# A change to a kernel

A Trainium2 kernel in raw Bass. Each change is traced through the code before it is run; then its result is given, and at the end why.

## The inputs

From the reference program:

~~~python
D_MODEL = 1024
BATCH = 1
SEQ = 1024
DEPTH = 1
DEC_BATCH = 8
DEC_SEQ = 4
PAST_LEN = 8192
PAGE_SIZE = 128
HGRN_KD = 128
HGRN_HEADS = D_MODEL // HGRN_KD
HGRN_VD = D_MODEL // HGRN_HEADS
HGRN_K = HGRN_HEADS * HGRN_KD
HGRN_V = HGRN_HEADS * HGRN_VD
CHUNK = 16
CONV_DIM = D_MODEL
CONV_WIDTH = 31
D_FF = -(-8 * D_MODEL // (3 * 256)) * 256
EPS = 1e-6
IN_SIZES = (HGRN_K, HGRN_K, HGRN_V, HGRN_V, CONV_DIM, CONV_DIM, D_MODEL, D_MODEL)
IN_COLS = sum(IN_SIZES)
IN_SPLITS = tuple(int(s) for s in np.cumsum(IN_SIZES)[:-1])
kernel_name = "hgrn2_conformer_gated_hybrid_step"
_drawn_inputs = setup_inputs
def setup_inputs(seed: int = 0) -> dict:
    key = jax.random.key(seed)
    ks = jax.random.split(key, 24)
    f32 = jnp.float32
    nrm = lambda k, shape, s: jax.random.normal(k, shape, f32) * s
    d = D_MODEL
    return {
        "x_prompt": nrm(ks[0], (BATCH, SEQ, d), 1.0),
        "x_sample": nrm(ks[1], (DEC_BATCH, DEC_SEQ, d), 1.0),
        "state_hgrn": nrm(ks[2], (DEPTH, DEC_BATCH, HGRN_HEADS, HGRN_KD, HGRN_VD), 0.5),
        "state_conv": nrm(ks[3], (DEPTH, DEC_BATCH, CONV_WIDTH - 1, CONV_DIM), 0.5),
        "c_prompt": nrm(ks[4], (BATCH, d), 1.0),
        "c_sample": nrm(ks[5], (DEC_BATCH, d), 1.0),
        "w_ada": nrm(ks[6], (DEPTH, d, 6 * d), 0.5 * d ** -0.5),
        "b_ada": nrm(ks[7], (DEPTH, 6 * d), 0.02),
        "norm_mix_w": 1.0 + nrm(ks[8], (DEPTH, d), 0.02),
        "w_in": nrm(ks[9], (DEPTH, d, IN_COLS), d ** -0.5),
        "b_in": nrm(ks[10], (DEPTH, IN_COLS), 0.02),
        "lb_logits": nrm(ks[11], (DEPTH + 1, HGRN_K), 1.0),
        "hgrn_norm_w": 1.0 + nrm(ks[12], (DEPTH, HGRN_V), 0.02),
        "conv_dw_w": nrm(ks[13], (DEPTH, CONV_WIDTH, CONV_DIM), CONV_WIDTH ** -0.5),
        "conv_dw_b": nrm(ks[14], (DEPTH, CONV_DIM), 0.02),
        "conv_ln_w": 1.0 + nrm(ks[15], (DEPTH, CONV_DIM), 0.02),
        "conv_ln_b": nrm(ks[16], (DEPTH, CONV_DIM), 0.02),
        "w_out": nrm(ks[17], (DEPTH, HGRN_V + CONV_DIM, d), (HGRN_V + CONV_DIM) ** -0.5),
        "norm_ffn_w": 1.0 + nrm(ks[18], (DEPTH, d), 0.02),
        "w_ffn_in": nrm(ks[19], (DEPTH, d, 2 * D_FF), d ** -0.5),
        "w_ffn_out": nrm(ks[20], (DEPTH, D_FF, d), D_FF ** -0.5),
        "norm_final_w": 1.0 + nrm(ks[21], (d,), 0.02),
    }
def setup_inputs(seed=0):
    import zlib
    import numpy as np
    out = dict(_drawn_inputs(seed))
    spreads = {}
    factors = {'norm_mix_w': 2.902,
     'hgrn_norm_w': 8.0,
     'conv_dw_b': 8.0,
     'conv_ln_w': 8.0,
     'conv_ln_b': 8.0,
     'norm_ffn_w': 8.0,
     'norm_final_w': 2.747}
    for name, (base, spread) in spreads.items():
        noise = np.random.default_rng([zlib.crc32(name.encode()), seed]).standard_normal(out[name].shape)
        drawn = base * np.exp(spread * noise) if base else spread * noise
        out[name] = __import__('jax').numpy.asarray(drawn.astype(out[name].dtype))
    for name, factor in factors.items():
        out[name] = (out[name] * factor).astype(out[name].dtype)
    return out
~~~

## The kernel

This version passes the check below. Parts that the changes do not touch are left out, as marked.

~~~python
import itertools
from contextlib import ExitStack
import concourse.bass as bass
from concourse import mybir
F32, F32R, I32 = mybir.dt.float32, mybir.dt.float32r, mybir.dt.int32
ACT = mybir.ActivationFunctionType
ALU = mybir.AluOpType
ds = bass.ds
P = 128
D = 1024
NJ = D // P
TP = 1024
NS, LS = 8, 4
TS = NS * LS
T = TP + TS
G, GW = 3, T // 3
NC = TP // P
LV = 7
# ... lines 19 to 22 left out
US = HIST + LS
FF = 2816
NF = FF // P
NSEQ = 1 + NS
EPS = 1e-6
SQ, SF, SV, SOG, SA, SB, SGA, SGB = range(8)
ORDER = (SB, SA, SV, SQ, SF, SOG, SGA)
NT = len(ORDER)
SH1, SC1, G1, SH2, SC2, G2 = range(6)
NADA = 4
V_BIN, V_MIX, V_HN, V_DWB, V_LNW, V_LNB, V_FFN, V_FIN = 0, 64, 72, 80, 88, 96, 104, 112
# ... lines 34 to 36 left out
V_DW = NVA + NVB
NDW = TAPS * NJ
NVEC = V_DW + NDW
N_VT0, N_VT1, N_MISC, N_DG, N_LV = range(5)
(N_SATT, N_KT0, N_KT1, N_KTS, N_KV0, N_KV1, N_O0, N_O1, N_OS, N_KVS0, N_KVS1, N_OT0, N_OT1, N_OT2) = range(11, 25)
NFILL = 25
BAND, LVB = 32, 5
SLOTS = 4
N_ADA1 = N_LV + 4
ADA_AT = {N_MISC: 0, N_SATT: 1}
ADA_BACK = {N_ADA1: 0, N_KTS: 1}
ACT_FILLS = (N_VT0, N_VT1, N_KT0, N_KT1, N_O0, N_O1, N_OS)
ADA_COL, BACK_COL = 384, 368
NREADY = LV + 2
# ... lines 51 to 55 left out
REC7 = NFILL * (NJ - 1)
LAST = ([("rec", n) for n in range(N_LV)] + [("mu", n) for n in range(3)] + [("rec", n) for n in range(N_LV, N_KV0)]
        + [("lnss", 0), ("rec", N_KV0), ("rec", N_KV1), ("lnr", 0), ("rec", N_O0), ("rec", N_O1), ("lnr", 1),
           ("rec", N_OS), ("lnr", 2)] + [("rec", n) for n in range(N_KVS0, NFILL)])
# ... lines 60 to 66 left out
ZT = NT * NJ
# ... lines 68 to 76 left out
KH = NJ // 2
# ... lines 78 to 102 left out
HIST_SLOT = 2 * SLOTS
# ... lines 104 to 113 left out
class Idx:
    def __init__(self, n, i=None, per=0):
        assert per % 2 == 0
        self.n, self.i, self.per = n, i, per
    def __add__(self, m):
        return Idx(self.n + m, self.i, self.per)
    @property
    def v(self):
        return self.n if self.i is None else self.i * self.per + self.n
    @property
    def half(self):
        return self.n // 2 if self.i is None else self.i * (self.per // 2) + self.n // 2
    @property
    def par(self):
        return self.n % 2
def wait(eng, sem, value):
    if isinstance(value, int) and value <= 0:
        return
    eng.wait_ge(sem, value)
def fill_in_slot(s):
    if s == N_OT0:
        return None
    n = s - (s > N_OT0)
    return n if n < NFILL else None
def heads(eng, body, end):
    for h in range(2):
        body(Idx(h), Idx(NT * h), Idx(NFILL * (h - 1)), h >= 1)
        end()
    with eng.Fori(1, NJ // 2) as i:
        for h in range(2):
            body(Idx(h, i, 2), Idx(NT * h, i, 2 * NT), Idx(NFILL * (h - 1), i, 2 * NFILL), True)
            end()
def wait_apart(eng, met, sem, value):
    if isinstance(value, int):
        wait(eng, sem, value)
        return
    value = eng.to_reg(value)
    eng.wait_ge(*met)
    eng.wait_ge(sem, value)
class Steps:
    def __init__(self, eng, chain, met):
        self.eng, self.chain, self.n, self.last, self.met = eng, chain, 0, None, met
    def do(self, ins):
        ins.then_inc(self.chain, 1)
        self.n += 1
        self.last = (self.chain, self.n)
    def tell(self, ins, sem, value):
        ins.then_inc(sem, 1)
        self.last = (sem, value)
    def settle(self):
        if self.last:
            self.eng.wait_ge(*self.last)
    def settle_apart(self):
        if self.last:
            wait_apart(self.eng, self.met, *self.last)
    def restart(self):
        self.settle_apart()
        if self.n:
            self.eng.sem_clear(self.chain)
        self.n, self.last = 0, None
def program(nc, x_prompt, x_sample, state_hgrn, state_conv, c_prompt, c_sample, w_ada, b_ada, norm_mix_w, w_in, b_in,
# ... lines 175 to 184 left out
    def at(name, shape, dt, offset):
        return nc.alloc_sbuf_tensor_at(name, shape, dt, offset=offset)
# ... lines 187 to 225 left out
    ident, ones = d("ident", [P, P]), d("ones", [P, 1])
# ... lines 227 to 231 left out
    vtok, ktok = r("vtok", [P, NC, P]), r("ktok", [P, NC, P])
    S, S0 = r("S", [P, NC, P]), r("S0", [P, NS, P])
# ... lines 234 to 237 left out
    q, v = r("q", [P, T]), r("v", [P, T])
    tot = r("tot", [P, T])
    up, us = r("up", [P, UT]), r("us", [P, NS, US])
    O, gate = r("O", [P, T]), r("gate", [P, T])
    aw = [r("aw0", [P, 8, P])]
    att_s = r("att_s", [TS, TS])
    vtok_s, ktok_s = r("vtok_s", [2 * TS, P]), r("ktok_s", [2 * TS, P])
    urow = r("urow", [HIST + TS, P])
    smask, bmask = r("smask", [TS, 3, TS], I32), r("bmask", [2 * TS, NS // 2])
    masks = d("masks", [P, LVB, BAND // 2], I32)
    same = d("same", [P, BAND], I32)
    attc = d("attc", [P, NC, BAND])
    arow = r("arow", [P, P])
    otok, otok_s = low_place("otok", [P, NC, P]), low_place("otok_s", [P, 2, P])
    osq = low_place("osq", [P, NC + 2, P])
    oss, ors = low_place("oss", [P, NC + 2]), low_place("ors", [P, NC + 2])
    eps = low_place("eps", [P, 1])
    mhalf = low_place("mhalf", [P, NC + 1])
    h2buf = low_place("h2buf", [P, GW])
    aw.append(at("aw1", [P, 8, P], F32, low_place.where["osq"]))
    wdiag = at("wdiag", [P, NJ, P], F32, low_place.where["otok"])
    acols = at("acols", [P, 2, 2, P], F32, low_place.where["otok"])
    vblk = at("vblk", [2 * TS, NS // 2, P], F32, r.where["ktok"])
    mbuf = [at(f"mbuf{i}", [P, GW], F32, low_place.where["otok"] + i * GW * 4) for i in range(MBUF)]
    assert MBUF * GW * 4 <= (2 * NC + 4) * P * 4
    t4_at = [low_place.where["otok"] + i * GW * 4 for i in range(MBUF)] + [low_place.where["h2buf"]]
    t4_hi = [at(f"t4_hi{i}", [P, GW], F32R, t4_at[i]) for i in range(KH)]
    t4_lo = [at(f"t4_lo{i}", [P, GW], F32R, t4_at[KH + i]) for i in range(KH)]
    t4_sum = [at(f"t4_sum{i}", [P, GW], F32, t4_at[KH + i]) for i in range(KH)]
    t_dif, t_sum = at("t_dif", [P, NJ, T], F32, A1), at("t_sum", [P, NJ, T], F32, A2)
    act2_hi, act2_lo = at("act2_hi", [P, NF, GW], F32R, A1), at("act2_lo", [P, NF, GW], F32R, A2)
    act2_raw = at("act2_raw", [P, NF, GW], F32, A2)
# ... lines 270 to 272 left out
    in_ysum = d.where["ysum"] + GW * 4
    def quarter(name, offset, dt):
        return at(name, [P, KH, P], dt, offset)
# ... lines 276 to 304 left out
    Z = [ctx.enter_context(nc.psum_tensor(f"Z{i}", [P, G, 512], F32)) for i in range(2)]
    R = [ctx.enter_context(nc.psum_tensor(f"R{i}", [P, 512], F32)) for i in range(2)]
# ... lines 307 to 314 left out
    fill_done, fill_evac = sem("fill_done"), two("fill_evac")
# ... lines 316 to 322 left out
    masks_ready, att_ready = sem("masks_ready"), sem("att_ready")
# ... lines 324 to 406 left out
    def store_last(eng, c, hf):
        c0, m = CHUNKS[c]
        t0, cols = (G - 1) * GW + c0, slice(hf * 512, (hf + 1) * 512)
        n = min(m, TP - t0)
        eng.dma_start(y_prompt[0, t0:t0 + n, cols], yout(c)[0:n, cols]).then_inc(y_stored[hf], 16)
        if n < m:
            eng.dma_start(y_sample.rearrange("s t d -> (s t) d")[:, cols], yout(c)[n:m, cols]).then_inc(y_stored[hf], 16)
# ... lines 414 to 426 left out
    def done(p, pos):
# ... lines 428 to 439 left out
    def t_slices(n):
        rows, cols = ((0, 0), (KH, 0), (0, 2))[n]
        return slice(rows, rows + KH), group(cols)
    def t_raw(n):
        rows, cols = t_slices(n)
# ... lines 445 to 449 left out
    with ctx:
        block = ctx.enter_context(nc.Block())
        @block.sync
        def _(sp):
# ... lines 454 to 470 left out
            def rows(row, tile, src):
# ... lines 472 to 499 left out
            sp.dma_start(cv_sample[0, :, 0:HIST - LS, :], state_conv[0, :, LS:HIST, :]).then_inc(hist_copied, 16)
# ... lines 501 to 526 left out
            def second_ada(hh, fill):
                sp.wait_ge(fill_done, fill.v + 1)
# ... lines 529 to 545 left out
            def body(h, t0, f, rec):
                for j in range(NT):
                    first = h.i is None and h.n == 0
                    load_block(t0 + j, win_v[:, :, ds(h.v * P + ORDER[j] * D, P)]) if not (first and j < 4) else None
                    if j == (4 if first else 1):
                        if first:
                            sp.wait_ge(hist_evac, 4)
                            sp.dma_start(hist_dram.rearrange("j p w -> p j w"), ht[:, :, :]).then_inc(ht_stored, 16)
                            sp.wait_ge(ht_stored, 16)
                        wait(sp, conv_done, h.v)
                        sp.dma_start(us[:, :, 0:HIST], hist_dram[ds(h.v, 1), :, :].rearrange(
                            "o p (s w) -> (o p) s w", w=HIST)).then_inc(hist_loaded, 16)
                        if not rec:
                            load_ada(h, 0)
                    early = h.i is None and h.n < 2
                    recurrence_io(j, h + (-1) if rec else None, f,
                                  None if early else h + (-2), None if early else f + (-NFILL))
# ... lines 563 to 571 left out
            for j in range(NJ):
# ... lines 573 to 581 left out
                if j == 5:
                    sp.wait_ge(m_stored, 16 * (NJ - 1))
                    sp.wait_ge(centred, NJ)
                    sp.wait_ge(fill_done, rec7(N_KTS).n + 1)
# ... lines 586 to 598 left out
            def load_residual(n):
                g, half = divmod(n, 2)
                rows = slice(half * NJ // 2, (half + 1) * NJ // 2)
# ... lines 602 to 650 left out
            def load_quarter(p, q):
                rows = slice(0, KH) if q in ("a11", "a21") else slice(KH, NJ)
                col = p * P + (FF if q in ("a21", "a22") else 0)
                sp.dma_start(raw[p % 2][q][:, :, :], wfi_v[:, rows, col:col + P]).then_inc(raw_loaded[p % 2][q], 16)
            def reload_x2(g, j):
                cols = slice((g - 1) * GW, g * GW)
                sp.dma_start(x2[:, j, group(g)], x2_dram[j, :, cols]).then_inc(x2_back(g, j)[0], 16)
# ... lines 658 to 679 left out
            for p in range(NF):
                ahead = p + 2 < NF
                if ahead:
                    sp.wait_ge(*done(p, P_A11))
# ... lines 684 to 686 left out
                if ahead:
                    sp.wait_ge(*low_ready(p, P_A22))
                    load_quarter(p + 2, "a22")
                    sp.wait_ge(*done(p, P_S3))
                    load_quarter(p + 2, "a21")
                    sp.wait_ge(*done(p, P_A12))
                    load_quarter(p + 2, "a12")
                if p == NF - 2:
                    sp.wait_ge(*done(p, P_A12))
# ... lines 696 to 700 left out
            sp.wait_ge(*done(NF - 1, P_A12))
# ... lines 702 to 709 left out
            for n in range(1, NJ):
                for kk in range(3):
                    ffn_out_block(1, n, kk)
                    if (n, kk) == (1, 0):
                        store_hidden(NF - 1)
                        sp.wait_ge(*done(NF - 1, P_A22))
# ... lines 716 to 740 left out
        def _(pe):
            mm, transpose = nc.tensor.matmul, nc.tensor.transpose
# ... lines 743 to 843 left out
            def z_tile(b, at_slot, slots, last_tile=False):
# ... lines 845 to 847 left out
                for g in range(G):
                    cols, out = slice(g * GW, (g + 1) * GW), Z[b.par][:, g, 0:GW]
# ... lines 850 to 876 left out
            def rows_of(bank, t0, w, recips):
                for c in range(0, w, P):
                    m = min(P, w - c)
                    i = (t0 + c) // P
                    last = mm(bank[:, c:c + m], recips[0:m, i:i + 1].to_broadcast([m, P]), ident[0:m, 0:m],
                              start=True, stop=True)
                return last
            def rec_fill(n, hh, fill, of):
# ... lines 885 to 891 left out
                if n in (N_VT0, N_VT1):
                    if n == N_VT0:
                        pe.wait_ge(*zfree(Idx(NT * hh.n + ORDER.index(SV), hh.i, NT * hh.per)))
                    for c in range(4):
                        cc = c + 4 * (n - N_VT0)
                        last = tr(bank[:, c * P:(c + 1) * P], v[:, cc * P:(cc + 1) * P], P)
                elif n == N_MISC:
                    pe.wait_ge(u_ready, hh.v + 1)
                    tr(bank[0:TS, 0:P], v[:, TP:T], P)
                    mm(bank[TS:2 * TS, 0:P], v[:, TP:T], ident[:, :], start=True, stop=True)
                    last = tr(bank[0:HIST + TS, P:2 * P], up[:, TP:UT], P)
                elif n == N_DG:
                    ready(R_START)
                    for c in range(NC):
                        for p in range(0, P, BAND):
                            t = c * P + p
                            last = mm(bank[p:p + BAND, c * BAND:(c + 1) * BAND], k[:, t:t + BAND], q[:, t:t + BAND],
                                      start=True, stop=True)
                elif N_LV <= n < N_LV + LV:
                    lv = n - N_LV
                    ready(R_START if lv == 0 else R_LEVEL + lv - 1)
                    if lv < LVB:
                        w = BAND // 2
                        for c in range(NC):
                            for p in range(0, P, BAND):
                                t = c * P + p
                                last = mm(bank[p:p + BAND, c * w:(c + 1) * w], k[:, t:t + BAND],
                                          halves(qd[:, t:t + BAND], 1 << lv, 1), start=True, stop=True)
                    else:
                        b = 1 << lv
                        for c in range(NC):
                            for p in range(0, P, 2 * b):
                                t = c * P + p
                                last = mm(bank[p:p + b, c * b:(c + 1) * b], k[:, t:t + b], qd[:, t + b:t + 2 * b],
                                          start=True, stop=True)
                elif n == N_SATT:
                    ready(R_LEVEL + 1)
                    mm(bank[0:TS, 0:TS], k0s[:, :], q[:, TP:T], start=True, stop=True)
                    mm(bank[0:TS, TS:2 * TS], k0s[:, :], q0s[:, :], start=True, stop=True)
                    last = mm(bank[0:TS, 2 * TS:3 * TS], k1s[:, :], q1s[:, :], start=True, stop=True)
                elif n in (N_KT0, N_KT1):
                    ready(R_LEVEL + LV - 1)
                    for c in range(4):
                        cc = c + 4 * (n - N_KT0)
                        last = tr(bank[:, c * P:(c + 1) * P], k[:, cc * P:(cc + 1) * P], P)
                elif n == N_KTS:
                    tr(bank[0:TS, 0:P], k[:, TP:T], P)
                    last = mm(bank[TS:2 * TS, 0:P], k[:, TP:T], ident[:, :], start=True, stop=True)
                elif n in (N_KV0, N_KV1):
                    read(N_KT0 + n - N_KV0)
                    for c in range(4):
                        cc = c + 4 * (n - N_KV0)
                        last = mm(bank[:, c * P:(c + 1) * P], ktok[:, cc, :], vtok[:, cc, :], start=True, stop=True)
                elif n in (N_O0, N_O1):
                    read(N_KV0 + n - N_O0)
                    pe.wait_ge(att_ready, hh.v + 1)
                    for c in range(4):
                        cc = c + 4 * (n - N_O0)
                        out = bank[:, c * P:(c + 1) * P]
                        last = mm(out, att[:, cc, :], vtok[:, cc, :], start=True, stop=cc == 0)
                        if cc:
                            last = mm(out, qd[:, cc * P:(cc + 1) * P], S[:, cc - 1, :], start=False, stop=True)
                elif n == N_OS:
                    pe.wait_ge(s0_loaded, (hh.v + 1) * 16)
                    own = [(s, bank[s % 4 * TS:(s % 4 + 1) * TS, s // 4 * P:(s // 4 + 1) * P]) for s in range(NS)]
                    for s, out in own:
                        mm(out, qd[:, TP:T], S0[:, s, :], start=s < 4, stop=False)
                    for s, out in own:
                        last = mm(out, att_s[:, :], vtok_s[0:TS, :], start=False, stop=s >= 4)
                elif n == N_KVS0:
                    ready(R_VBLK)
                    both = bank, small(fill + 1)
                    mm(both[0][:, :], ktok_s[0:TS, :], vblk[0:TS, :, :], start=True, stop=True).then_inc(fill_done, 1)
                    last = mm(both[1][:, :], ktok_s[TS:2 * TS, :], vblk[TS:2 * TS, :, :], start=True, stop=True)
                elif n in (N_OT0, N_OT1):
                    pe.wait_ge(o_scaled, hh.v + 1)
                    for c in range(4):
                        last = tr(bank[:, c * P:(c + 1) * P], otok[:, c + 4 * (n - N_OT0), :], P)
                else:
                    for c in range(2):
                        last = tr(bank[:, c * P:(c + 1) * P], otok_s[:, c, :], P)
                if n in ADA_BACK:
                    last = mm(bank[:, BACK_COL:BACK_COL + 2 * NSEQ], arow[:, :], fold2[:, :, :], start=True, stop=True)
                if n in ADA_AT:
                    last = ada(bank, hh, ADA_AT[n])
                last.then_inc(fill_done, 1)
            def token_sums(bank, row, n):
                for c in range(0, n, P):
                    m = min(P, n - c)
                    last = mm(bank[0:m, c // P:c // P + 1], row[:, c:c + m], ones[:, :], start=True, stop=True)
                return last
            def body(h, t0, f, rec):
                first = h.i is None and h.n == 0
                at = [HIST_SLOT if first else 0]
                def slot():
                    if first and at[0] < HIST_SLOT + 4:
                        hist_turn(at[0] - HIST_SLOT)
                    n = fill_in_slot(at[0])
                    if rec and n is not None:
                        rec_fill(n, h + (-1), f + n, lambda m: f + m)
                    at[0] += 1
                for j in range(2 if first else 0, NT):
                    z_tile(t0 + j, slot, (1, 3, 5, 7))
            heads(pe, body, lambda: None)
            at = [0]
            def last_slot():
# ... lines 998 to 1019 left out
                last.then_inc(fill_done, 1)
            for j in range(NJ):
                z_tile(Idx(ZT + j), last_slot, LAST_AFTER, j == NJ - 1)
            def x2_fill(g, n):
# ... lines 1024 to 1030 left out
                last.then_inc(fill_done, 1)
# ... lines 1032 to 1040 left out
            def tail_fill(g, n):
# ... lines 1042 to 1055 left out
                last.then_inc(fill_done, 1)
# ... lines 1057 to 1172 left out
        def _(dve):
# ... lines 1174 to 1233 left out
            def prompt_low(j):
                for n, half in enumerate(HALF_PROMPT):
                    dve.wait_ge(h_hi_ready, 2 * j + n + 1)
                    ins = V.scalar_tensor_tensor(h_lo[:, j, half], hbuf[j % 3][:, half], mod[:, SH1 * NJ + j, 0:1],
# ... lines 1238 to 1268 left out
            def level_up(lv, hh):
# ... lines 1270 to 1277 left out
                if lv == 0:
                    st.settle()
                    st.do(V.tensor_copy(q1s[:, :], qd[:, TP:T]))
                    st.do(V.tensor_copy(k1s[:, :], k[:, TP:T]))
                    st.settle()
            def rec_evac(n, hh, fill):
                bank = R[fill.par]
                done = evac(fill)
# ... lines 1286 to 1289 left out
                if n == N_DG:
                    wait_apart(dve, met, fill_done, fill.v + 1)
                else:
                    dve.wait_ge(fill_done, fill.v + 1)
# ... lines 1294 to 1298 left out
                if n in ADA_AT:
                    st.do(V.tensor_copy(arow[:, :], bank[:, ADA_COL:ADA_COL + P]))
                if n == N_VT0:
                    rec_start(hh)
                elif n == N_MISC:
                    if not (hh.i is None and hh.n == 0):
                        wait(dve, u_stored, hh.v * 32)
                    st.do(V.tensor_copy(vtok_s[:, :], bank[0:2 * TS, 0:P]))
                    st.tell(V.tensor_copy(urow[:, :], bank[0:HIST + TS, P:2 * P]), *done)
                    rec_totals()
                elif n == N_DG:
                    wait_apart(dve, met, att_ready, hh.v)
                    st.settle_apart()
                    st.tell(V.copy_predicated(attc[:, :, :], same[:, :].unsqueeze(1).to_broadcast([P, NC, BAND]),
                                              bank[:, 0:NC * BAND].rearrange("p (c n) -> p c n", c=NC)), *done)
                elif N_LV <= n < N_LV + LVB:
# ... lines 1315 to 1319 left out
                    mask = masks[:, lv, :].rearrange("p (n b) -> p n b", b=b).unsqueeze(1).to_broadcast(
                        [P, NC, BAND // 2 // b, b])
                    st.settle_apart()
                    st.tell(V.copy_predicated(out, mask, data), *done)
                elif N_LV <= n < N_LV + LV:
# ... lines 1325 to 1327 left out
                    for p in range(0, P, 2 * b):
                        ins = V.tensor_copy(att[p:p + b, :, p + b:p + 2 * b],
                                            bank[p:p + b, 0:NC * b].rearrange("p (c n) -> p c n", c=NC))
                        st.do(ins) if p + 2 * b < P else st.tell(ins, *done)
                elif n == N_SATT:
                    for m in range(3):
                        st.settle_apart()
                        ins = V.copy_predicated(att_s[:, :], smask[:, m, :], bank[0:TS, m * TS:(m + 1) * TS])
                        st.do(ins) if m < 2 else st.tell(ins, *done)
                elif n == N_KTS:
                    st.tell(V.tensor_copy(ktok_s[:, :], bank[0:2 * TS, 0:P]), *done)
                elif n in (N_KV0, N_KV1):
                    if n == N_KV1:
                        wait(dve, state_stored, hh.v * 16)
                    for c in range(4):
                        cc = c + 4 * (n - N_KV0)
                        add = bank[:, c * P:(c + 1) * P]
                        if cc == 0:
                            st.do(V.tensor_copy(S[:, 0, :], add))
                            continue
                        st.settle()
                        ins = V.scalar_tensor_tensor(S[:, cc, :], S[:, cc - 1, :], totals(LV)[:, cc:cc + 1], add,
                                                     ALU.mult, ALU.add)
                        st.do(ins) if c < 3 else st.tell(ins, *done)
                    if n == N_KV1:
                        st.tell(V.tensor_tensor(vblk[:, :, :], vtok_s[:, :].unsqueeze(1).to_broadcast([2 * TS, NS // 2, P]),
                                                bmask[:, :].unsqueeze(2).to_broadcast([2 * TS, NS // 2, P]), ALU.mult),
                                operands_ready, hh.v * NREADY + R_VBLK)
                elif n in (N_KVS0, N_KVS1):
                    for s in range(4):
                        seq = s + (0 if n == N_KVS0 else 4)
                        ins = V.scalar_tensor_tensor(S0[:, seq, :], S0[:, seq, :],
                                                     totals(2)[:, TP // 4 + seq:TP // 4 + seq + 1],
                                                     bank[:, s * P:(s + 1) * P], ALU.mult, ALU.add)
                        st.do(ins) if s < 3 else st.tell(ins, *done)
# ... lines 1363 to 1365 left out
                elif n in (N_OT0, N_OT1):
# ... lines 1367 to 1370 left out
                    st.tell(V.scalar_tensor_tensor(O[:, t:t + 4 * P], bank[:, :], column(V_HN, hh.v), gate[:, t:t + 4 * P],
                                                   ALU.mult, ALU.mult), *done)
                else:
                    for c in range(2):
                        t = TP + c * TS // 2
                        own = bank[:, c * (P + TS // 2):c * (P + TS // 2) + 4 * (TS + LS)].rearrange(
                            "p (s t) -> p s t", t=TS + LS)[:, :, 0:LS]
                        ins = V.scalar_tensor_tensor(
                            O[:, t:t + TS // 2].rearrange("p (s t) -> p s t", t=LS), own, column(V_HN, hh.v),
                            gate[:, t:t + TS // 2].rearrange("p (s t) -> p s t", t=LS), ALU.mult, ALU.mult)
                        st.do(ins) if c == 0 else st.tell(ins, *done)
            def conv_tap(n, h):
# ... lines 1383 to 1389 left out
                ins = V.scalar_tensor_tensor(yp, xp, w, yp, ALU.mult, ALU.add)
# ... lines 1391 to 1394 left out
            def samples_terms(h):
                dve.wait_ge(hist_loaded, (h.v + 1) * 16)
                wait(dve, gate_ready, h.v)
                first = us[:, :, 0:LS]
# ... lines 1399 to 1442 left out
            def body(h, t0, fl, rec):
                taps = iter(range(TAPS))
                hh = h + (-1)
                first = h.i is None and h.n == 0
                samples_at, taps_at = (SAMPLE_SLOT0, TAP_SLOT0) if first else (SAMPLE_SLOT, TAP_SLOT)
                for j in range(NT):
                    if not (first and j == 0):
                        low(t0 + (j + 1))
                    if j:
                        tile_read(j - 1, h, t0)
                    for s in range(SLOTS):
                        slot = SLOTS * j + s
                        n = fill_in_slot(slot)
                        if n == 0 and rec and h.i is None:
                            dve.wait_ge(masks_ready, 1)
                        if rec and n is not None:
                            rec_evac(n, hh, fl + n)
                        if rec and slot == GATE_SLOT:
                            gate_product(h, t0)
                        if rec and slot == SUM_SLOT:
                            channel_sum(h)
                        if first and HIST_SLOT <= slot < HIST_SLOT + 4:
                            n = slot - HIST_SLOT
                            dve.wait_ge(hist_turned, n + 1)
                            st.tell(V.tensor_copy(ht[:, 2 * n:2 * n + 2, :].rearrange("p j w -> p (j w)"),
                                                  R[n % 2][:, 0:2 * NS * HIST]), hist_evac, n + 1)
                        if slot == samples_at:
                            samples_terms(h)
                        if slot == samples_at + 1:
                            samples_sum(h)
                        if slot >= taps_at:
                            if h.i is None and slot == taps_at:
                                dve.wait_ge(xt_first if first else xt_stored, 16)
                            for tap in itertools.islice(taps, 1 if first and slot in SLOW_SLOTS else 2):
                                conv_tap(tap, h)
# ... lines 1478 to 1508 left out
            def gated_first(j):
                c = NJ + j
                if j < 6:
                    dve.wait_ge(*m_landed(c))
                    own = merged_at(c)[0]
                else:
                    dve.wait_ge(*zfree(Idx(ZT + j)))
                    own = tab[j % 2][:, 0:GW]
                st.tell(V.tensor_tensor(merged_at(c)[0], own, yb[:, j, group(0)], ALU.mult), m_prod, j + 1)
            for n, (kind, m) in enumerate(LAST):
# ... lines 1519 to 1535 left out
                else:
                    dve.wait_ge(fill_done, fill.n + 1)
# ... lines 1538 to 1587 left out
            def mean_squares(bank, parts, div, fill):
                dve.wait_ge(fill_done, fill + 1)
                for n, (m, cols) in enumerate(parts):
                    ins = V.tensor_scalar(ms9[0:m, cols], bank[0:m, cols], 1.0 / div, EPS, ALU.mult, ALU.add)
                    st.do(ins) if n < len(parts) - 1 else st.tell(ins, *evac(Idx(fill)))
            THREE = ((P, slice(0, 2)), (GW - 2 * P, slice(2, 3)))
            def x2_evac(g, n):
# ... lines 1595 to 1598 left out
                dve.wait_ge(fill_done, fill + 1)
# ... lines 1600 to 1605 left out
            for n in range(G * NJ):
# ... lines 1607 to 1623 left out
                for m, make in enumerate(todo):
                    st.settle()
                    ins = make()
                    st.do(ins) if m < len(todo) - 1 else st.tell(ins, *zfree(t))
            st.restart()
            def tail_evac(g, n, half=None):
# ... lines 1630 to 1633 left out
                dve.wait_ge(fill_done, fill + 1)
                if n == 1:
                    for j in half:
                        x = x2[:, j, g * GW:(g + 1) * GW]
                        ins = V.scalar_tensor_tensor(x, x, vec[:, V_FIN + j:V_FIN + j + 1], R[fill % 2][:, 0:GW],
# ... lines 1639 to 1710 left out
            def t_low(n):
                dve.wait_ge(t_hi_ready, n + 1)
                if n < 3:
                    rows, cols = t_slices(n)
                    st.do(V.tensor_tensor(h2_lo[:, rows, cols], t_raw(n), h2_hi[:, rows, cols].bitcast(F32), ALU.subtract))
                    return
                for kt in range(KH):
                    ins = V.tensor_tensor(t4_lo[kt][:, :], t4_sum[kt][:, :], t4_hi[kt][:, :].bitcast(F32), ALU.subtract)
                    st.do(ins) if kt < KH - 1 else st.tell(ins, t_split, 1)
            def q_sum(p, n):
                own = raw[p % 2]
# ... lines 1722 to 1725 left out
                if p and n < 2:
                    dve.wait_ge(*done(p - 1, P_S2 if n else P_S1))
                st.settle()
                st.tell(V.tensor_tensor(own[out][:, :, :], own[x][:, :, :], own[y][:, :, :], op), q_summed, 4 * p + n + 1)
            def q_low(p, pos):
                dve.wait_ge(q_hi_ready, PRODUCTS * p + pos + 1)
                if p and pos == P_A22:
                    dve.wait_ge(*done(p - 1, P_A22))
# ... lines 1734 to 1766 left out
            for p in range(NF):
# ... lines 1768 to 1773 left out
                dve.wait_ge(*done(p, P_S2))
# ... lines 1775 to 1783 left out
                dve.wait_ge(*done(p, P_S3))
# ... lines 1785 to 1800 left out
                dve.wait_ge(*done(p, P_S4))
# ... lines 1802 to 1811 left out
                dve.wait_ge(*done(p, P_A22))
# ... lines 1813 to 1826 left out
            for n in range(NJ):
                def between(kk):
                    if (n, kk) in BACK_SLOT:
                        hidden2_low(BACK_SLOT[n, kk])
                    if kk == 1:
                        ins = V.tensor_scalar(wdiag[:, n, :], ident[:, :], vec[:, V_FIN + n:V_FIN + n + 1], None, ALU.mult)
# ... lines 1833 to 1853 left out
        def _(act):
# ... lines 1855 to 1891 left out
            def tile_read(kind, h, t, before):
# ... lines 1893 to 1898 left out
                elif kind == SV:
                    if before is not None:
                        act.wait_ge(fill_done, (before + N_MISC).v + 1)
# ... lines 1902 to 1919 left out
            def fill_read(n, hh, fill):
                bank = R[fill.par]
                left, count = evac(fill)
                act.wait_ge(fill_done, fill.v + 1)
# ... lines 1924 to 1936 left out
            def scale(hh):
                act.wait_ge(o_recip, hh.v + 1)
                for c in range(NC + 2):
                    own = otok[:, c, :] if c < NC else otok_s[:, c - NC, :]
                    last = A(own, own, ACT.Identity, scale=ors[:, c:c + 1])
                last.then_inc(o_scaled, 1)
            def body(h, t0, f, rec):
                for j in range(NT):
                    if not (h.i is None and h.n == 0 and j == 0):
                        hi(t0 + (j + 1))
                    if j:
                        tile_read(ORDER[j - 1], h, t0 + (j - 1), f if rec else None)
                    elif rec:
                        tile_read(SGA, h + (-1), t0 + (-1), None)
                    if j == 3 and rec:
                        spread(h + (-1), f + (N_LV + LVB - 1))
                    if j == 5 and rec:
                        scale(h + (-1))
                    for s in range(SLOTS * j, SLOTS * (j + 1)):
                        n = fill_in_slot(s)
                        if rec and n in ACT_FILLS:
                            fill_read(n, h + (-1), f + n)
# ... lines 1959 to 1975 left out
            def ln_apply(n):
                j, cols = n % NJ, group(n // NJ)
                act.wait_ge(ln_scaled, n + 1)
                wait(act, ln_done, n - 5 if n < LN_EARLY else n - 3)
                A(ln_temp(n), yb[:, j, cols], ACT.Sigmoid, bias=vec[:, V_LNB + j:V_LNB + j + 1]).then_inc(ln_sig, 1)
# ... lines 1981 to 2073 left out
            def t_high(n):
# ... lines 2075 to 2077 left out
                if n < 3:
                    rows, cols = t_slices(n)
                    A(h2_hi[:, rows, cols], t_raw(n), ACT.Copy).then_inc(t_hi_ready, 1)
# ... lines 2081 to 2084 left out
            def q_high(p, pos):
# ... lines 2086 to 2090 left out
                if p:
                    act.wait_ge(*done(p - 1, pos))
# ... lines 2093 to 2114 left out
            def tail_copy(g, n):
# ... lines 2116 to 2119 left out
                act.wait_ge(fill_done, fill + 1)
                A(ystage[0:m, half * 512:(half + 1) * 512], R[fill % 2][0:m, :], ACT.Copy).then_inc(fill_evac[fill % 2], 1)
            for p in range(NF):
# ... lines 2123 to 2125 left out
                act.wait_ge(*done(p, P_A11))
# ... lines 2127 to 2131 left out
                act.wait_ge(*done(p, P_S1))
# ... lines 2133 to 2140 left out
                act.wait_ge(*done(p, P_A12))
# ... lines 2142 to 2149 left out
                else:
                    act.wait_ge(*done(p, P_S3))
# ... lines 2152 to 2159 left out
            act.wait_ge(*done(NF - 1, P_A22))
# ... lines 2161 to 2192 left out
        def _(pool):
# ... lines 2194 to 2213 left out
            for row in range(0, P, 32):
                own = fold2[:, row // 64, :]
# ... lines 2216 to 2233 left out
            st.tell(Q.tensor_tensor(xs[:, :, :], xt[:, :, TP:T], rsrow[:, TP:T].unsqueeze(1).to_broadcast([P, NJ, TS]),
                                    ALU.mult), xs_scaled, 1)
            def samples(j):
# ... lines 2237 to 2242 left out
                st.do(Q.tensor_tensor(seqs(h_hi[:, j, TP:T]), seqs(xs[:, j, :]), shift, ALU.add))
                st.do(Q.tensor_tensor(seqs(full), seqs(xs[:, j, :]), shift, ALU.add))
                st.settle()
                st.tell(Q.tensor_tensor(h_lo[:, j, TP:T], full, h_hi[:, j, TP:T].bitcast(F32), ALU.subtract),
                        hs_ready, j + 1)
            for j in range(NJ):
                samples(j)
            pool.wait_ge(h_ready, NJ)
            st.restart()
            def make_masks():
                for buf in (att[:, :, :], attc[:, :, :], att_s[:, :], smask[:, :, :].bitcast(F32)):
                    st.do(Q.memset(buf, 0.0))
                st.do(Q.memset(S[0:2 * TS, LVB, 0:2 * NS], 1.0))
                def select(ap, op, fill, base, pattern, channel):
                    st.settle()
                    st.do(Q.affine_select(out=ap, in_=ap, compare_op=op, fill=fill, base=base, pattern=pattern,
                                          channel_multiplier=channel))
                def bands(out, wide, n):
                    st.settle()
# ... lines 2262 to 2265 left out
                for lv in range(LVB):
                    b = 1 << lv
                    ap = S[:, lv, 0:HB]
                    st.do(Q.memset(ap, 1.0))
                    select(ap, ALU.is_ge, 0.0, 0, [[-2 * b, HB // b], [0, b]], 1)
                    select(ap, ALU.is_ge, 0.0, b - 1, [[2 * b, HB // b], [0, b]], -1)
                    bands(masks[:, lv, :].bitcast(F32), ap, BAND // 2)
                bands(same[:, :].bitcast(F32), ident, BAND)
                one = smask[:, 0, :].bitcast(F32)
                select(one, ALU.not_equal, 1.0, 0, [[-1, TS]], 1)
                one = smask[:, 1, :].bitcast(F32).rearrange("p (n two) -> p n two", two=2)[:, :, 1]
                select(one, ALU.not_equal, 1.0, 0, [[-2, TS // 2]], 1)
                one = smask[:, 2, :].bitcast(F32).rearrange("p (n four) -> p n four", four=4)[:, :, 2:4]
                st.do(Q.memset(one, 1.0))
                select(one, ALU.is_ge, 0.0, 0, [[-4, NS], [0, 2]], 1)
                select(one, ALU.is_ge, 0.0, 1, [[4, NS], [0, 2]], -1)
                own = S[0:2 * TS, LVB, 0:2 * NS]
                select(own, ALU.is_ge, 0.0, 0, [[-LS, 2 * NS]], 1)
                select(own, ALU.is_ge, 0.0, LS - 1, [[LS, 2 * NS]], -1)
                st.settle()
                st.tell(Q.tensor_tensor(bmask[:, :], own[:, 0:NS // 2], own[:, NS + NS // 2:2 * NS], ALU.add),
                        masks_ready, 1)
            make_masks()
            st.restart()
            def gated(c):
                g, m = divmod(c, M2)
                j = m - NJ
                own = merged_at(c)[0]
                pool.wait_ge(*m_landed(c))
                st.tell(Q.tensor_tensor(own, own, yb[:, j, group(g)], ALU.mult), m_prod, NJ * g + j + 1)
# ... lines 2296 to 2383 left out
~~~

## The check

Each version is built for the chip and then run in the instruction-level simulator with its race detector on. The run must end, and the outputs must be finite and agree with the reference within bounds. A version can fail by a data race, a semaphore race, a deadlock, NaN or inf, wrong values, a read of memory that it has not written, or a refusal by the build. The simulator fills memory that was never written with NaN and refuses most reads of bytes that still belong to an earlier tile. The race detector takes semaphore waits and drains, with what follows from them, as order. Queue order serves between TensorE's matmuls and transposes, except in the row-tile case below; on another engine it does not order a compute instruction's write after an earlier compute instruction's read, whatever the distance. It also counts as data races, when nothing orders them, two engines on one PSUM bank and 32-partition quadrant, reads included; two matmuls from different row tiles of one tiling mode into one bank and quadrant; and two Pool instructions in which different Q7 cores both read or both write the same 16 partitions, the cores being counted from each operand's start partition. A wait on an engine's compute instruction covers its earlier compute instructions. Most reads of SBUF or PSUM bytes last written under another tensor's name are refused, padding included.

## Change 1, to the kernel above

~~~diff
--- before.py
+++ after.py
@@ -41,6 +41,8 @@
 (N_SATT, N_KT0, N_KT1, N_KTS, N_KV0, N_KV1, N_O0, N_O1, N_OS, N_KVS0, N_KVS1, N_OT0, N_OT1, N_OT2) = range(11, 25)
 NFILL = 25
 BAND, LVB = 32, 5
+COPIES = P // TS
+OWN = NS // COPIES
 SLOTS = 4
 N_ADA1 = N_LV + 4
 ADA_AT = {N_MISC: 0, N_SATT: 1}
@@ -241,9 +243,9 @@
     O, gate = r("O", [P, T]), r("gate", [P, T])
     aw = [r("aw0", [P, 8, P])]
     att_s = r("att_s", [TS, TS])
-    vtok_s, ktok_s = r("vtok_s", [2 * TS, P]), r("ktok_s", [2 * TS, P])
+    vtok_s, ktok_s = r("vtok_s", [COPIES * TS, P]), r("ktok_s", [COPIES * TS, P])
     urow = r("urow", [HIST + TS, P])
-    smask, bmask = r("smask", [TS, 3, TS], I32), r("bmask", [2 * TS, NS // 2])
+    smask, bmask = r("smask", [TS, 3, TS], I32), r("bmask", [COPIES * TS, OWN])
     masks = d("masks", [P, LVB, BAND // 2], I32)
     same = d("same", [P, BAND], I32)
     attc = d("attc", [P, NC, BAND])
@@ -257,7 +259,7 @@
     aw.append(at("aw1", [P, 8, P], F32, low_place.where["osq"]))
     wdiag = at("wdiag", [P, NJ, P], F32, low_place.where["otok"])
     acols = at("acols", [P, 2, 2, P], F32, low_place.where["otok"])
-    vblk = at("vblk", [2 * TS, NS // 2, P], F32, r.where["ktok"])
+    vblk = at("vblk", [COPIES * TS, OWN, P], F32, r.where["ktok"])
     mbuf = [at(f"mbuf{i}", [P, GW], F32, low_place.where["otok"] + i * GW * 4) for i in range(MBUF)]
     assert MBUF * GW * 4 <= (2 * NC + 4) * P * 4
     t4_at = [low_place.where["otok"] + i * GW * 4 for i in range(MBUF)] + [low_place.where["h2buf"]]
@@ -898,7 +900,8 @@
                 elif n == N_MISC:
                     pe.wait_ge(u_ready, hh.v + 1)
                     tr(bank[0:TS, 0:P], v[:, TP:T], P)
-                    mm(bank[TS:2 * TS, 0:P], v[:, TP:T], ident[:, :], start=True, stop=True)
+                    for c in range(1, COPIES):
+                        mm(bank[c * TS:(c + 1) * TS, 0:P], v[:, TP:T], ident[:, :], start=True, stop=True)
                     last = tr(bank[0:HIST + TS, P:2 * P], up[:, TP:UT], P)
                 elif n == N_DG:
                     ready(R_START)
@@ -936,7 +939,8 @@
                         last = tr(bank[:, c * P:(c + 1) * P], k[:, cc * P:(cc + 1) * P], P)
                 elif n == N_KTS:
                     tr(bank[0:TS, 0:P], k[:, TP:T], P)
-                    last = mm(bank[TS:2 * TS, 0:P], k[:, TP:T], ident[:, :], start=True, stop=True)
+                    for c in range(1, COPIES):
+                        last = mm(bank[c * TS:(c + 1) * TS, 0:P], k[:, TP:T], ident[:, :], start=True, stop=True)
                 elif n in (N_KV0, N_KV1):
                     read(N_KT0 + n - N_KV0)
                     for c in range(4):
@@ -961,8 +965,11 @@
                 elif n == N_KVS0:
                     ready(R_VBLK)
                     both = bank, small(fill + 1)
-                    mm(both[0][:, :], ktok_s[0:TS, :], vblk[0:TS, :, :], start=True, stop=True).then_inc(fill_done, 1)
-                    last = mm(both[1][:, :], ktok_s[TS:2 * TS, :], vblk[TS:2 * TS, :, :], start=True, stop=True)
+                    for c in (0, 2, 1, 3):
+                        rows, cols = slice(c * TS, (c + 1) * TS), slice(c % 2 * OWN * P, (c % 2 + 1) * OWN * P)
+                        last = mm(both[c // 2][:, cols], ktok_s[rows, :], vblk[rows, :, :], start=True, stop=True)
+                        if c == 1:
+                            last.then_inc(fill_done, 1)
                 elif n in (N_OT0, N_OT1):
                     pe.wait_ge(o_scaled, hh.v + 1)
                     for c in range(4):
@@ -1303,7 +1310,7 @@
                 elif n == N_MISC:
                     if not (hh.i is None and hh.n == 0):
                         wait(dve, u_stored, hh.v * 32)
-                    st.do(V.tensor_copy(vtok_s[:, :], bank[0:2 * TS, 0:P]))
+                    st.do(V.tensor_copy(vtok_s[:, :], bank[0:COPIES * TS, 0:P]))
                     st.tell(V.tensor_copy(urow[:, :], bank[0:HIST + TS, P:2 * P]), *done)
                     rec_totals()
                 elif n == N_DG:
@@ -1335,7 +1342,7 @@
                         ins = V.copy_predicated(att_s[:, :], smask[:, m, :], bank[0:TS, m * TS:(m + 1) * TS])
                         st.do(ins) if m < 2 else st.tell(ins, *done)
                 elif n == N_KTS:
-                    st.tell(V.tensor_copy(ktok_s[:, :], bank[0:2 * TS, 0:P]), *done)
+                    st.tell(V.tensor_copy(ktok_s[:, :], bank[0:COPIES * TS, 0:P]), *done)
                 elif n in (N_KV0, N_KV1):
                     if n == N_KV1:
                         wait(dve, state_stored, hh.v * 16)
@@ -1350,8 +1357,8 @@
                                                      ALU.mult, ALU.add)
                         st.do(ins) if c < 3 else st.tell(ins, *done)
                     if n == N_KV1:
-                        st.tell(V.tensor_tensor(vblk[:, :, :], vtok_s[:, :].unsqueeze(1).to_broadcast([2 * TS, NS // 2, P]),
-                                                bmask[:, :].unsqueeze(2).to_broadcast([2 * TS, NS // 2, P]), ALU.mult),
+                        st.tell(V.tensor_tensor(vblk[:, :, :], vtok_s[:, :].unsqueeze(1).to_broadcast([COPIES * TS, OWN, P]),
+                                                bmask[:, :].unsqueeze(2).to_broadcast([COPIES * TS, OWN, P]), ALU.mult),
                                 operands_ready, hh.v * NREADY + R_VBLK)
                 elif n in (N_KVS0, N_KVS1):
                     for s in range(4):
@@ -2252,7 +2259,7 @@
             def make_masks():
                 for buf in (att[:, :, :], attc[:, :, :], att_s[:, :], smask[:, :, :].bitcast(F32)):
                     st.do(Q.memset(buf, 0.0))
-                st.do(Q.memset(S[0:2 * TS, LVB, 0:2 * NS], 1.0))
+                st.do(Q.memset(S[:, LVB, 0:COPIES * NS], 1.0))
                 def select(ap, op, fill, base, pattern, channel):
                     st.settle()
                     st.do(Q.affine_select(out=ap, in_=ap, compare_op=op, fill=fill, base=base, pattern=pattern,
@@ -2279,12 +2286,16 @@
                 st.do(Q.memset(one, 1.0))
                 select(one, ALU.is_ge, 0.0, 0, [[-4, NS], [0, 2]], 1)
                 select(one, ALU.is_ge, 0.0, 1, [[4, NS], [0, 2]], -1)
-                own = S[0:2 * TS, LVB, 0:2 * NS]
-                select(own, ALU.is_ge, 0.0, 0, [[-LS, 2 * NS]], 1)
-                select(own, ALU.is_ge, 0.0, LS - 1, [[LS, 2 * NS]], -1)
-                st.settle()
-                st.tell(Q.tensor_tensor(bmask[:, :], own[:, 0:NS // 2], own[:, NS + NS // 2:2 * NS], ALU.add),
-                        masks_ready, 1)
+                own = S[:, LVB, 0:COPIES * NS]
+                select(own, ALU.is_ge, 0.0, 0, [[-LS, COPIES * NS]], 1)
+                select(own, ALU.is_ge, 0.0, LS - 1, [[LS, COPIES * NS]], -1)
+                st.settle()
+                st.do(Q.tensor_copy(bmask[:, :], own[:, 0:OWN]))
+                for c in range(1, COPIES):
+                    st.settle()
+                    first = c * (NS + OWN)
+                    ins = Q.tensor_tensor(bmask[:, :], bmask[:, :], own[:, first:first + OWN], ALU.add)
+                    st.do(ins) if c < COPIES - 1 else st.tell(ins, masks_ready, 1)
             make_masks()
             st.restart()
             def gated(c):
~~~

### Trace

1. The hunks, in order.
- Constants: `COPIES = P // TS` = 128 / 32 = 4, `OWN = NS // COPIES` = 2.
- `vtok_s`, `ktok_s` grow from [64, 128] to [128, 128]; `bmask` goes from [64, 4] to [128, 2].
- `vblk` goes from [64, 4, 128] to [128, 2, 128], still placed over `ktok`.
- PE `N_MISC`: three identity matmuls, into partitions 32, 64, 96 of `bank[:, 0:P]`, in place of one.
- PE `N_KTS`: the same for `k`.
- PE `N_KVS0`: four matmuls in the order 0, 2, 1, 3 into `both[c // 2]` (R0, R1); `fill_done` rides on c = 1 and on the last.
- DVE `N_MISC` and `N_KTS`: the copies read 128 partitions of the bank.
- DVE `N_KV1`: the `vblk` product takes shape [128, 2, 128].
- Pool `make_masks`: the memset and selects cover `S[:, LVB, 0:32]`; `bmask` is built by one copy and three adds; `masks_ready` rides on the last add.

2. Space. Bytes per partition: `vtok_s` and `ktok_s` stay at 512, `bmask` falls from 16 to 8, `vblk` from 2048 to 1024 inside the 4096 of `ktok`. Nothing grows along the free dimension. The allocator `r` is left out.

3. `N_MISC` on PE. Does a later write spoil an earlier copy? The outputs are `bank[0:32]`, `[32:64]`, `[64:96]`, `[96:128]`, columns 0:128. The operands `v[:, TP:T]` and `ident[:, :]` start at partition 0 with 128 rows, so these are column tiles of one row tile, and queue order serves. Each has `start=True, stop=True`. The Trainium skill, page "PSUM — Partial Sum Buffer", states that the first-matmul flag clears the written bits, not the data, so `tr(bank[0:HIST + TS, P:2 * P], ...)` and `ada` at `ADA_COL` = 384 leave columns 0:128 intact. The DVE copy `bank[0:COPIES * TS, 0:P]` follows `dve.wait_ge(fill_done, fill.v + 1)`, which the final matmul of the fill increments. All 128 partitions read were written in this fill.

4. `N_KTS`. The four writes have the same form. `ADA_BACK` adds a matmul at `BACK_COL` = 368 onward, clear of columns 0:128, and `last.then_inc(fill_done, 1)` lands on it. `ktok_s[:, :]` is written whole under its own name before `N_KVS0`: the DVE copy precedes the `vblk` product on the same engine, and PE waits on that product through `ready(R_VBLK)`, which covers earlier DVE instructions.

5. The mask. After the two selects `own[p, n]` is 1 where p − 4n ≥ 0 and 3 + 4n − p ≥ 0, that is n = p // 4, for n in 0..31. Partition p = 32c' + 4s + t has n = 8c' + s. The terms take columns `first = c * (NS + OWN)`: 0:2, 10:12, 20:22, 30:32, the last ending at the bound of 32.
- c = 0: n = 0, 1, copy 0, sequences 0, 1.
- c = 1: n = 10, 11, copy 1, sequences 2, 3.
- c = 2: n = 20, 21, copy 2, sequences 4, 5.
- c = 3: n = 30, 31, copy 3, sequences 6, 7.
So copy c owns sequences 2c and 2c + 1. Each add is preceded by `st.settle()`, and every operand starts at partition 0, so each Q7 core keeps its own 16 partitions. The widened memset shares `S[:, LVB]` with no level: the loop uses `S[:, lv, 0:HB]` for lv < 5. `masks_ready` is still incremented once.

6. The `vblk` product. Both inputs start at partition 0 and broadcast to [128, 2, 128]. `vblk` covers bytes 0:1024 of `ktok` on all partitions, now 64:128 as well. PE read `ktok` in `N_KV0` and `N_KV1`; DVE waited on `fill_done` for `N_KV1` before this write, which orders it. The next head rewrites `ktok` in `fill_read`, whose body is left out.

7. `N_KVS0` layout, with `OWN * P` = 256:
- c = 0: rows 0:32, `both[0][:, 0:256]`.
- c = 2: rows 64:96, `both[1][:, 0:256]`.
- c = 1: rows 32:64, `both[0][:, 256:512]`, increments `fill_done`.
- c = 3: rows 96:128, `both[1][:, 256:512]`, increments `fill_done` at the end of `rec_fill`.
DVE reads `bank[:, s * P:(s + 1) * P]` for `seq = s` from the first bank and `s + 4` from the second. Sequence 2c + o lies at column (c % 2) · 256 + 128 · o of bank c // 2: sequence 3 at 384 of the first bank, sequence 4 at 0 of the second. The mapping agrees. The fill adds two increments, as before. The first increment, on c = 1, covers c = 0, and DVE's first evacuation touches only `both[0]` while c = 3 writes `both[1]`, so PE and DVE do not meet in a bank.

8. Do two row tiles write one bank unordered? The stationary operand `ktok_s[rows, :]` is 32 rows by 128 columns, so each matmul is a 32-row tile writing all 128 output partitions, all four quadrants. The Trainium skill, page "TensorE: Matmul & The Clock Gate", states that the row position follows the partition at which the operands start, and that such matmuls run concurrently, starting a few nanoseconds apart. So c = 0 is row tile 0 and c = 1 is row tile 32, in one tiling mode, both into `both[0]`; c = 2 (tile 64) and c = 3 (tile 96) both go into `both[1]`. The passing code gave `ktok_s[0:TS]` to `both[0]` and `ktok_s[TS:2 * TS]` to `both[1]`, one row tile to a bank.

9. What stands between c = 0 and c = 1? The loop body holds only `mm` and `last.then_inc(fill_done, 1)`. There is no `pe.wait_ge` and no drain. The matmul c = 2 lies between them, but it is a third row tile into the other bank and orders nothing. The increment on c = 1 is awaited by DVE, not by PE before c = 3. The check grants queue order between TensorE instructions except across row tiles, and counts two matmuls from different row tiles of one mode into one bank and quadrant as a data race. Disjoint columns (0:256 against 256:512) do not help: the Trainium skill's PSUM page states that different row tiles cannot use one bank at the same time and that software has to synchronise them. The pair (0, 1) races on `both[0]`, and the pair (2, 3) on `both[1]`.

10. When is it met? `N_KVS0` = 20, and `fill_in_slot` returns 20 at slot 20 (below `N_OT0` = 22), in the body of h = 1, the first with `rec` true. Every run passes there.

11. Legality. Start partitions 0, 32, 64, 96 are the allowed tile positions; both operands of each matmul start on the same partition; each output of 256 fp32 lies in one bank. No printed line gives ground for a refusal.

12. Weighing. The masks, copies, layout and semaphore counts are consistent, so values would be right. The one fault is the unordered pair of row tiles in each PSUM bank in `N_KVS0`, independent of schedule and reached on the first recurrence. The forecast is a data race reported as a PSUM bank conflict between the c = 0 and c = 1 matmuls.

Verdict before the run: it fails with a data race (chance of passing: 5 in 100).

### Result

The version failed with a data race.

~~~text
PsumBankConflict: PSUM bank conflict (core 0): PE WRITE(R0) and the earlier PE WRITE(R0) both use PSUM bank 6, partitions 0-31, and nothing orders them: the earlier instruction is PE instruction #1453 and engine PE is only synchronized with PE instructions through #1434. PSUM collision: two Tensor Engine matmuls from different row tiles (stationary operands at SBUF partitions 0 and 32, tiling mode 32x128) write the same PSUM bank quadrant (partitions 0-127 and 0-127) without ordering. The PE array runs different row tiles of one tiling mode concurrently; on trn2 this is NRT error 1004 (PSUM_COLLISION) at 4 or more fp32 columns per matmul and silently wrong sums at 1-2 columns.
Prior Instruction I-2983 :  PE Matmult wait:S[fill_evac1]>=10 out=[dt.float32@R0_set:[[512, 128], [1, 256]]] in=[dt.float32@vblk_125_set:[[256, 32], [1, 256]], dt.float32@ktok_s_106_set:[[128, 32], [1, 128]]] start_tensor_calc=True stop_tensor_calc=True tile_size=(32, 128) tile_position=(0, 0) 
Current Instruction I-2985 :  PE Matmult out=[dt.float32@R0_set+256:[[512, 128], [1, 256]]] in=[dt.float32@vblk_125_set+8192:[[256, 32], [1, 256]], dt.float32@ktok_s_106_set+4096:[[128, 32], [1, 128]]] start_tensor_calc=True stop_tensor_calc=True tile_size=(32, 128) tile_position=(32, 0)  update:S[fill_done]++1
~~~

## Trying a fix

Step 9 of the trace found this fault: I-2983 is c = 0 (row tile 0, `R0` columns 0:256), I-2985 is c = 1 (row tile 32, columns 256:512), both in bank 6. Four row tiles share two banks, so PE must wait between the pairs.

~~~diff
--- before.py
+++ after.py
@@ -324,4 +324,5 @@
     m_stored, u_stored, ada_loaded = sem("m_stored"), sem("u_stored"), sem("ada_loaded")
     masks_ready, att_ready = sem("masks_ready"), sem("att_ready")
+    kvs_first = sem("kvs_first")
     const_ready = sem("const_ready")
     met = (const_ready, 2)
@@ -968,7 +969,9 @@
                     for c in (0, 2, 1, 3):
                         rows, cols = slice(c * TS, (c + 1) * TS), slice(c % 2 * OWN * P, (c % 2 + 1) * OWN * P)
+                        if c == 1:
+                            pe.wait_ge(kvs_first, hh.v + 1)
                         last = mm(both[c // 2][:, cols], ktok_s[rows, :], vblk[rows, :, :], start=True, stop=True)
-                        if c == 1:
-                            last.then_inc(fill_done, 1)
+                        if c in (2, 1):
+                            last.then_inc(kvs_first if c == 2 else fill_done, 1)
                 elif n in (N_OT0, N_OT1):
                     pe.wait_ge(o_scaled, hh.v + 1)
~~~

The increment on c = 2 covers c = 0, so the wait before c = 1 orders both pairs, (0, 1) and (2, 3), while 0 and 2 stay free of each other in different banks. `kvs_first` rises once per head, after the wait of the previous head, so `hh.v + 1` is exact and cannot deadlock. `fill_done` keeps its count. The new risks are one more semaphore and whatever the conflict hid in left-out lines; both look small. Chance of passing: 88 in 100.

The patched version passed the check.

The run confirms that no other fault is met. It does not show the pair on `both[1]` racing unpatched (not run on a chip). The patch cures the fault: the wait orders (0, 1) and (2, 3) and keeps the four-tile scheme. It gives up the overlap of c = 1 with c = 2 and of c = 3 with c = 0, which share no bank. A wait on c = 0 alone before c = 1 would leave c = 1 beside c = 2, but c = 3 would then need a wait on c = 2 of its own. That `hh.v + 1` is also exact for the last head rests on `last_slot`, whose body is left out; the passing run goes through it.

## Why change 1 failed

The deciding rule comes from the check and from the Trainium skill, page "PSUM — Partial Sum Buffer": matmuls from different row tiles of one tiling mode may not write one bank and quadrant unless software orders them. Before the change the two row tiles had no wait between them either; having one bank each protected them.

A chip would be harmed (not run): page and message agree on error 1004 from 4 fp32 columns per matmul, and these have 256.

The trace in hindsight. Steps 8 and 9 decided it, and they hold. The wait `fill_evac1>=10` likely belongs to fill 21 (21 // 2 = 10), which fits step 10's first recurrence.

The first result settles step 11: the version built and ran as far as `N_KVS0`. The patched version keeps the masks, copies and layout, and its pass bears out step 12's "values would be right". Step 9's second pair on `both[1]` was reported in no run, since the first stopped before it and the patch orders it too.

Step 3 rested on the left-out `ada` and `tr`, step 4 on `ready`, step 5 on `bands`, step 7 on `small`, none marked as such; steps 2 and 6 declared `r` and `fill_read` left out.

To carry over. When a change splits a matmul into tiles whose operands start at different partitions, list the row tile, PSUM bank and quadrants of each. Two row tiles of one tiling mode writing one bank and quadrant need an order between them, by a wait on TensorE or a drain, or else separate banks or quadrants; disjoint columns and interleaved issue order do not order them.
